# A change to a kernel

A Trainium2 kernel in raw Bass. Each change is traced through the code before it is run; then its result is given, and at the end why.

## The inputs

From the reference program:

~~~python
D_MODEL = 1024
BATCH = 1
SEQ = 256
DEPTH = 2
N_META = 16
CHUNK = 128
PAD = CHUNK
ROPE_THETA = 10000.0
EPS = 1e-6
LB_FLOOR = 1e-30
RET_HEADS = 4
RET_DK = 128
RET_DV = 256
HG_HEADS = 8
HG_DK = 128
HG_DV = 128
DA_HEADS = 8
DA_DH = 64
DA_DV = 2 * DA_DH
N_BRANCH = 3
BRANCH_WIDTH = 1024
D_FF = 2816
CONV_W = 3
Q_BLOCK = 128
MASK_VALUE = -1e30
RET_QK_W = RET_HEADS * RET_DK
RET_V_W = RET_HEADS * RET_DV
HG_K_W = HG_HEADS * HG_DK
HG_V_W = HG_HEADS * HG_DV
DA_QK_W = DA_HEADS * 2 * DA_DH
DA_V_W = DA_HEADS * DA_DV
IN_SPLITS = (RET_QK_W, RET_QK_W, RET_V_W, RET_V_W, HG_K_W, HG_K_W, HG_V_W, HG_V_W, DA_QK_W, DA_QK_W, DA_V_W, N_BRANCH * D_MODEL)
IN_WIDTH = sum(IN_SPLITS)
F32 = jnp.float32
N_EVEN = (DEPTH + 1) // 2
N_ODD = DEPTH // 2
MEM_LEN = 256
NORM_EPS = 1e-6
MLA_HEADS = 8
MLA_NOPE = 64
MLA_ROPE = 32
MLA_QK = MLA_NOPE + MLA_ROPE
MLA_V = 64
MLA_Q_RANK = 384
MLA_KV_RANK = 256
ROPE_BASE = 10000.0
RW_HEADS = 8
RW_HEAD = 64
RW_DIM = RW_HEADS * RW_HEAD
def setup_inputs(seed=0):
    out = dict(first_inputs(seed))
    for name, value in second_inputs(seed + 1).items():
        if name != "x":
            out[name + "_2"] = value
    return out
def setup_inputs(seed=0):
    import zlib
    import numpy as np
    out = dict(_drawn_inputs(seed))
    spreads = {}
    factors = {'da_subln_g': 2.749,
     'ffn_conv_b': 3.36,
     'mla_q_norm_2': 6.647,
     'mla_kv_norm_2': 3.754,
     'mla_q_hnorm_2': 7.172,
     'mla_k_hnorm_2': 7.194,
     'rw_a0_2': 2.961,
     'rw_ln_b_2': 6.118,
     'ssm_conv_b_2': 3.108,
     'xa_norm_x_2': 7.274,
     'xa_norm_mem_2': 5.133,
     'xa_q_hnorm_2': 8.0,
     'xa_k_hnorm_2': 6.944}
    for name, (base, spread) in spreads.items():
        noise = np.random.default_rng([zlib.crc32(name.encode()), seed]).standard_normal(out[name].shape)
        drawn = base * np.exp(spread * noise) if base else spread * noise
        out[name] = __import__('jax').numpy.asarray(drawn.astype(out[name].dtype))
    for name, factor in factors.items():
        out[name] = (out[name] * factor).astype(out[name].dtype)
    return out
~~~

## The kernel

This version passes the check below. Parts that the changes do not touch are left out, as marked.

~~~python
import math
from contextlib import ExitStack
import numpy as np
import concourse.bass as bass
from concourse import mybir
F32 = mybir.dt.float32
F32R = mybir.dt.float32r
I32 = mybir.dt.int32
U8 = mybir.dt.uint8
ALU = mybir.AluOpType
ACT = mybir.ActivationFunctionType
X = mybir.AxisListType.X
P = 128
NT = 272
NM = 16
PW = 25300
NS = 256
MLT, ADD, SUB, MAX, MIN = ALU.mult, ALU.add, ALU.subtract, ALU.max, ALU.min
TOK = [(0, 16), (16, 128), (144, 128)]
def vec_plan():
    names = []
    for li in range(2):
# ... lines 23 to 28 left out
    at, plan = 0, {}
# ... lines 30 to 33 left out
CONSTS = [("ident", 128), ("ones", 128), ("bones", 128), ("p1", 128), ("p2", 128), ("p3", 128), ("neg", 128),
          ("c1", NT), ("s1", NT), ("c2", NT), ("s2", NT), ("dm", 4 * NT), ("inv3", 1)]
MASKS = 17
def const_plan():
    at, plan = 0, {}
    for n, w in CONSTS:
        plan[n] = (at, w)
        at += w
    return plan, at
class Queue:
    def __init__(self, name, sem, chain):
        self.name, self.sem, self.chain, self.n, self.items = name, sem, chain, 0, []
    def __call__(self, fn, *waits, inc=True):
        w = [x for x in flat(waits)]
        if self.chain and self.n:
            w.append((self.sem, self.n))
        self.items.append((w, fn, self.sem if inc else None, 1))
        if inc:
            self.n += 1
        return (self.sem, self.n)
    @property
    def t(self):
        return (self.sem, self.n)
    def dma(self, out, in_, sem, *waits):
        self.items.append((list(flat(waits)), lambda e: e.dma_start(out, in_), sem, 16))
    def emit(self, eng):
        seen = {}
        for waits, fn, sem, by in self.items:
            for s, v in waits:
                if v > seen.get(id(s), 0):
                    eng.wait_ge(s, v)
                    seen[id(s)] = v
            ins = fn(eng)
            if sem is not None:
                ins.then_inc(sem, by)
def flat(x):
    for y in x:
        if y is None:
            continue
        if isinstance(y, list):
            yield from flat(y)
        else:
            yield y
def bc(ap, n):
    return ap.unsqueeze(len(ap.shape)).broadcast_to(list(ap.shape) + [n])
def build(nc, A, out_ap):
    plan = []
    with ExitStack() as ctx:
        _build(nc, A, out_ap, ctx, "l_", None, plan)
    with ExitStack() as ctx:
        _build(nc, A, out_ap, ctx, "", plan, [])
def _build(nc, A, out_ap, ctx, tag, blocks, seen_blocks):
    def sb(name, shape, dt=F32):
        return ctx.enter_context(nc.sbuf_tensor(tag + name, shape, dt))
    def sem(name):
        return ctx.enter_context(nc.semaphore(tag + name))
    PE = Queue("tensor", sem("s_pe"), False)
    V = Queue("vector", sem("s_v"), True)
    S = Queue("scalar", sem("s_a"), True)
    G = Queue("gpsimd", sem("s_g"), True)
    SY = Queue("sync", sem("s_sy"), False)
    NRAW, NHL = 3, 3
    raw = [sb(f"raw{i}", [P, 2048]) for i in range(NRAW)]
    rsem = [sem(f"s_raw{i}") for i in range(NRAW)]
    WH = [sb(f"wh{i}", [P, 1024], F32R) for i in range(NHL)]
    WL = [sb(f"wl{i}", [P, 1024], F32R) for i in range(NHL)]
    XH, XL = sb("xh", [P, 8, NT], F32R), sb("xl", [P, 8, NT], F32R)
# ... lines 101 to 107 left out
    TB = sb("tb", [P, 2, NT])
    lam_in = TB[:, :, :].rearrange("p a b -> p (a b)")[:, 0:512]
    rs = sb("rs", [P, 2, NT])
    BX = SQ = sb("bx", [P, 4, NT])
    RSb = sb("rsb", [P, 2 * 656])
    PB = sb("pbuf", [P, 2, 2 * NT])
    lbt = sb("lbt", [P, 6, 8])
    with nc.sbuf_tensor(tag + "pool", [P, PW], F32) as POOL:
        pass
    with nc.sbuf_tensor(tag + "hidh", [P, 22, NT], F32R) as HIDH, nc.sbuf_tensor(tag + "hidl", [P, 22, NT], F32R) as HIDL:
        pass
    with nc.sbuf_tensor(tag + "below", [P, 8192], F32), nc.sbuf_tensor(tag + "x2h", [P, 8, NS], F32R) as X2H, \
            nc.sbuf_tensor(tag + "x2l", [P, 8, NS], F32R) as X2L:
        pass
    def pv(at, shape, parts=P):
        n = int(np.prod(shape))
        assert at + n <= PW, (at, shape)
        v = POOL[0:parts, at:at + n]
        if len(shape) == 2:
            v = v.rearrange("p (a b) -> p a b", b=shape[1])
        if len(shape) == 3:
            v = v.rearrange("p (a b c) -> p a b c", b=shape[1], c=shape[2])
        return v
    banks = [ctx.enter_context(nc.psum_tensor(f"{tag}pb{i}", [P, 512], F32)) for i in range(8)]
    bfree = [None] * 8
    pnext = [0]
    def C(n, a=0, b=None):
        at, w = cplan[n]
        return cst[:, at + a:at + (w if b is None else b)]
    def vc(n, j=0, rows=(0, P)):
        at, w = plan[n]
        return vec[rows[0]:rows[1], at + j:at + j + 1]
# ... lines 140 to 142 left out
    def load(dst, src):
        S.dma(dst, src, s_in)
        nin[0] += 16
# ... lines 146 to 150 left out
    IN = (s_in, nin[0])
# ... lines 152 to 155 left out
    ONE = sm[:, 62:63]
    V(lambda e: e.memset(ONE, 1.0))
    V(lambda e: e.tensor_copy(msk[:, :, :], POOL[:, 2200:2200 + MASKS * P].rearrange("p (a b) -> p a b", b=P)), IN)
    rsfree = [None, None]
    bxfree = sqfree = [None] * 4
    tbfree = [None, None]
    def mm(out, l, r, a, z, *w, inc=None):
        return PE(lambda e: e.matmul(out, lhsT=l, rhs=r, start=a, stop=z, skip_group_check=True),
                  *w, inc=z if inc is None else inc)
    def tr(out, i, idn, *w, inc=True):
        return PE(lambda e: e.transpose(out, i, idn), *w, inc=inc)
    spent = [0.0]
    def width(o):
        n_ = 1
        for x in o.shape[1:]:
            n_ *= x
        return n_
    def cost(Q, o, times=1):
        spent[0] += (0.25 + width(o) / 1200) if Q is S else (0.13 + times * width(o) / 960)
    table = [None]
    def tables(f):
        if f in (ACT.Exp, ACT.Ln):
            if table[0] != "ln_exp":
                S.items.append(([], lambda e: e.preload_act_table_set("natural_log_exp_and_others"), None, 0))
                table[0] = "ln_exp"
        elif f in (ACT.Sigmoid, ACT.Sin):
            table[0] = "other"
    def tt(Q, o, a, b, op, *w):
        cost(Q, o)
        return Q(lambda e: e.tensor_tensor(o, a, b, op), *w)
    def ts(Q, o, a, s1, op0, s2=None, op1=None, *w):
        cost(Q, o)
        if op1 is None:
            return Q(lambda e: e.tensor_scalar(o, a, s1, None, op0), *w)
        return Q(lambda e: e.tensor_scalar(o, a, s1, s2, op0, op1), *w)
    def stt(o, a, s, b, op0, op1, *w):
        cost(V, o)
        return V(lambda e: e.scalar_tensor_tensor(out=o, in0=a, scalar=s, in1=b, op0=op0, op1=op1), *w)
    def act(o, i, f, *w, scale=1.0, bias=0.0, acc=None):
        tables(f)
        cost(S, o)
        if acc is None:
            return S(lambda e: e.activation(o, i, f, bias=bias, scale=scale), *w)
        return S(lambda e: e.activation(o, i, f, bias=bias, scale=scale, accum_out=acc), *w)
    def cp(Q, o, i, *w):
        cost(Q, o)
        if Q is S:
            return S(lambda e: e.activation(o, i, ACT.Copy), *w)
        return Q(lambda e: e.tensor_copy(o, i), *w)
    def rcp(o, i, *w):
        cost(V, o, 6)
        return V(lambda e: e.reciprocal(o, i), *w)
    def sigm(o, i, *w, scale=1.0):
        if scale < 0:
            t = ts(V, o, i, 44.0, MIN, None, None, *w)
        else:
            t = ts(V, o, i, -44.0, MAX, None, None, *w)
        act(o, o, ACT.Exp, t, scale=-scale)
        act(o, o, ACT.Ln, bias=ONE[0:o.shape[0]])
        return act(o, o, ACT.Exp, scale=-1.0)
    def rsqrt_mean(dst, src, n, eps, *w):
        act(dst, src, ACT.Ln, *w, scale=1.0 / n, bias=eps)
        return act(dst, dst, ACT.Exp, scale=-0.5)
    class Norm:
        def __init__(self, src, n, kt=8):
            self.src, self.n, self.kt, self.done, self.pending = src, n, kt, 0, []
        def push(self, k, w):
            sq = SQ[:, k % 4, 0:self.n]
            t = act(sq, self.src[:, k, :], ACT.Square, w, sqfree[k % 4])
            self.pending.append((k, sq, t))
        def sum(self, keep=0):
            while len(self.pending) > keep:
                k, sq, t = self.pending.pop(0)
                m = mm(banks[7][:, 0:self.n], C("ones"), sq, self.done == 0, self.done == self.kt - 1,
                       t, bfree[7] if self.done == 0 else None, inc=True)
                sqfree[k % 4] = m
                self.done += 1
                self.last = m
        def finish(self, dst, gname, w=None):
            self.sum()
            assert self.done == self.kt
            n_ = self.n
            t = rsqrt_mean(rs[:, 0, 0:n_], banks[7][:, 0:n_], self.kt * P, EPS6, self.last, V.t)
            bfree[7] = t
            out = []
            for k in range(self.kt):
                x = BX[:, k % 4, 0:n_]
                q = stt(x, self.src[:, k, :], vc(gname, k), rs[:, 0, 0:n_], MLT, MLT, t, bxfree[k % 4])
                out.append(split_x(k, x, n_, q, w))
                bxfree[k % 4] = out[-1]
            rsfree[0] = V.t
            return out
    def split_x(k, x, n_, *w, to=None):
        hi, lo = to or (XH, XL)
        a = act(hi[:, k, 0:n_], x, ACT.Copy, *w)
        return tt(V, lo[:, k, 0:n_], x, hi[:, k, 0:n_].bitcast(F32), SUB, a)
    def norm_now(src, n_, dst, gname, w):
        nm = Norm(src, n_)
        for k in range(8):
            nm.push(k, w)
            nm.sum(1)
        return nm.finish(dst, gname, w)
    pieces = []
    for bi, (src, kn, cn) in enumerate(blocks or []):
        pieces += [(bi, o, kn) for o in range(0, cn, P)]
    last_piece = {bi: i for i, (bi, _, _) in enumerate(pieces)}
    hlfree = [None] * NHL
    parted = []
    sent = [0]
    def send(bi):
        src, kn, cn = blocks[bi]
        i = bi % NRAW
        w_ = parted[last_piece[bi - NRAW]] if bi >= NRAW else (IN if bi == 0 else None)
        SY.dma(raw[i][:, 0:kn * cn].rearrange("p (k c) -> p k c", c=cn), src, rsem[i], w_)
    def part(upto):
        while len(parted) <= min(upto, len(pieces) - 1):
            g = len(parted)
            bi, o, kn = pieces[g]
            while sent[0] <= bi + NRAW - 1 and sent[0] < len(blocks) and (
                    sent[0] < NRAW or last_piece[sent[0] - NRAW] < g):
                send(sent[0])
                sent[0] += 1
            i, cn = bi % NRAW, blocks[bi][2]
            src = raw[i][:, 0:kn * cn].rearrange("p (k c) -> p k c", c=cn)[:, :, o:o + P]
            hi = WH[g % NHL][:, 0:kn * P].rearrange("p (k c) -> p k c", c=P)
            lo = WL[g % NHL][:, 0:kn * P].rearrange("p (k c) -> p k c", c=P)
            landed = (rsem[i], 16 * (bi // NRAW + 1))
            a = S(lambda e, hi=hi, src=src: e.activation(hi, src, ACT.Copy), landed, hlfree[g % NHL])
            parted.append(G(lambda e, lo=lo, src=src, hi=hi: e.tensor_tensor(lo, src, hi.bitcast(F32), SUB), a))
    taken = [0, 0]
    def take(Wv, k0, kn, c0, cn):
        seen_blocks.append((Wv[:, k0:k0 + kn, c0:c0 + cn], kn, cn))
        if blocks is not None:
            assert blocks[taken[0]][1:] == (kn, cn)
        taken[0] += 1
    def piece():
        g = taken[1]
        taken[1] += 1
        if blocks is not None:
            part(g + NHL - 1)
        return g, parted[g] if blocks is not None else None
    credit = [0.0]
    def step(bg, budget=None):
        if bg is None:
            return False
        credit[0] = min(credit[0], 0.0) + (1e9 if budget is None else budget)
        while credit[0] > 0:
            at_ = spent[0]
            try:
                next(bg)
            except StopIteration:
                credit[0] = 0.0
                return False
            credit[0] -= spent[0] - at_ + 0.05
            if budget is None:
                credit[0] = 0.0
        return True
    def project(W, KT, c0, cn, places, rhs, n, w, evac, bg=None, budget=None):
        Wv = W.rearrange("(k p) c -> p k c", p=P)
        chunks = [(k0, min(8, KT - k0)) for k0 in range(0, KT, 8)]
        bank = []
        for _ in places:
            bank.append(pnext[0] % 3)
            pnext[0] += 1
        for k0, kn in chunks:
            take(Wv, k0, kn, c0, cn)
        for k0, kn in chunks:
            for mi, place in enumerate(places):
                g, there = piece()
                b = bank[mi]
                o = banks[b][:, 0:n]
                hi, lo = WH[g % NHL], WL[g % NHL]
                for k in range(kn):
                    kk = k0 + k
                    xh, xl = rhs(kk)
                    wk = w[kk] if isinstance(w, list) and len(w) == KT else w
                    c = slice(k * P, (k + 1) * P)
                    mm(o, hi[:, c], xh, kk == 0, False, there, wk, bfree[b] if kk == 0 else None)
                    mm(o, hi[:, c], xl, False, False)
                    last = mm(o, lo[:, c], xh, False, kk == KT - 1, inc=k == kn - 1)
                hlfree[g % NHL] = last
                if k0 + kn == KT:
                    bfree[b] = evac(place, o, last)
                step(bg, 2.3 * kn / 8)
    def drain(bg):
        while step(bg):
            pass
    def copier(dst, w=None):
        turn = [0]
        def f(place, o, t):
            turn[0] += 1
            return cp(S if turn[0] % 2 else V, dst(place), o, t, w)
        return f
    def both():
        return [V.t, S.t]
    def linear(W, KT, c0, cn, rhs, n, w, evac, bg=None, base=0):
        for a in range(0, cn, 256):
            c = min(256, cn - a)
            project(W, KT, c0 + a, c, [base + (a + o) // P for o in range(0, c, P)], rhs, n, w, evac, bg)
    def token_major(dst, toks, n, w=None):
        pend = []
        def flush():
            while pend:
                j, x, t = pend.pop()
                b = pnext[0] % 3
                pnext[0] += 1
                o = 0
                outs = []
                for i, (t0, tn) in enumerate(toks):
                    m = tr(banks[b][0:tn, o:o + P], x[:, t0:t0 + tn], ident, t, bfree[b])
                    outs.append((i, tn, o))
                    o += P
                tbfree[j % 2] = m
                Q = S if j % 2 else V
                for i, tn, o in outs:
                    bfree[b] = cp(Q, dst[0:tn, i, j * P:(j + 1) * P], banks[b][0:tn, o:o + P], m, w)
        def f(place, o, t):
            flush()
            x = TB[:, place % 2, 0:n]
            r = cp(V if place % 2 else S, x, o, t, tbfree[place % 2])
            pend.append((place, x, r))
            return r
        f.flush = flush
        return f
    def linear_t(W, KT, c0, cn, rhs, n, w, dst, toks, bg=None, free=None):
        f = token_major(dst, toks, n, free)
        linear(W, KT, c0, cn, rhs, n, w, f, bg)
        f.flush()
    def attention(heads, maps, kd, qf, kf, vf, qtiles, ktiles, causal, ev, bufs, w, obase, lam=None, W3=None, bk=(3, 4, 5, 6, 7)):
        units = [(hh, qi) for hh in range(heads) for qi in range(len(qtiles))]
        e_dim = vf(0, 0).shape[1]
        nq_all = sum(q[1] for q in qtiles)
        pfree = [None, None]
# ... lines 389 to 391 left out
        for u in range(len(units) + 1):
            if u < len(units):
                hh, qi = units[u]
                q0, nq, nk = qtiles[qi]
                b0 = bk[0:maps] if u % 2 == 0 or maps == 2 else (bk[1],)
                ms = []
                for m in range(maps):
                    B = banks[b0[m]]
                    t = mm(B[0:nq, 0:nk], qf(hh, m)[:, q0:q0 + nq], kf(hh, m)[:, 0:nk], True, not causal,
                           w, bfree[b0[m]])
                    if causal:
                        t = mm(B[0:nq, nk - nq:nk], C("ident")[0:nq, 0:nq], C("neg")[0:nq, 0:nq], False, True)
                    ms.append((B, t))
                pb = bufs["P"][u % 2]
                st = sm[:, 32 + 8 * (u % 2):40 + 8 * (u % 2)]
# ... lines 407 to 423 left out
            if pend:
# ... lines 425 to 427 left out
                B = banks[bk[2]]
# ... lines 429 to 442 left out
                if qi == len(qtiles) - 1:
                    O = banks[bk[3 + hh % 2]]
# ... lines 445 to 459 left out
    tt(V, lbt[:, 0, :], vec[:, p1:p1 + 8], vec[:, p0:p0 + 8], SUB, IN)
    def logsig(dst, src, tmp, *w):
        a = act(tmp, src, ACT.Abs, *w)
        act(tmp, tmp, ACT.Exp, scale=-1.0)
        a = act(tmp, tmp, ACT.Ln, bias=ONE)
        return stt(dst, src, 0.0, tmp, MIN, SUB, a, *w)
# ... lines 466 to 485 left out
    PBV = [PB[:, i, :].rearrange("p (m k) -> p m k", m=2) for i in range(2)]
    class Off:
        def __init__(self, base, q0):
            self.base, self.q0 = base, q0
        def __getitem__(self, key):
            r, c = key
            return self.base[r, c.start - self.q0:c.stop - self.q0]
    def wts(q0s, sizes):
        out = []
        for i in range(2):
            o, row = 656 * i, []
            for q0, n in zip(q0s, sizes):
                row.append(Off(RSb[:, o:o + n], q0))
                o += n
            out.append(row)
        return out
    def rope(dst, src, perm, cc, ss, scale, w, bank, j, n=NT, rows=P):
        B = banks[bank]
        tmp = BX[0:rows, j, 0:n]
        t = mm(B[0:rows, 0:n], C(perm)[0:rows, 0:rows], src, True, True, w, bfree[bank])
        t = stt(tmp, B[0:rows, 0:n], scale, ss, MLT, MLT, t, bxfree[j])
        bfree[bank] = t
        stt(dst, src, scale, cc, MLT, MLT, w)
        bxfree[j] = tt(V, dst, dst, tmp, ADD)
        return bxfree[j]
    def rms_out(src, k, n, feat, bank, w, q, onesm=None, rows=P, eps=EPS6):
# ... lines 512 to 523 left out
    HQ, HK, HC = pv(0, [8, NT]), pv(2176, [8, NT]), pv(4352, [8, NT])
    WK = [pv(6528, [4, NT]), pv(7616, [4, NT])]
# ... lines 526 to 528 left out
    HV = pv(9216, [3, 1024])
    DV = pv(12288, [3, 1024])
    DQ, DK = pv(15360, [8, NT]), pv(17536, [8, NT])
    RQ, RK = pv(19712, [4, NT]), pv(20800, [4, NT])
    BH = pv(21888, [8, NT])
    MG = pv(0, [24, NT])
    HGR = pv(6528, [8, NT])
    RV = HV
    DO = DQ
    YB = pv(6528, [8, NT])
    RO = pv(12288, [8, NT])
    RG = DK
    LA = float(np.log(np.float32(1e-30)))
    def halves(x, t0, s, i):
        return x[:, :, t0:NT].rearrange("p h (b two s) -> p h b two s", two=2, s=s)[:, :, :, i, :]
# ... lines 544 to 577 left out
    def hgrn(li, w):
# ... lines 579 to 581 left out
        for half in range(2):
# ... lines 583 to 587 left out
            for lv in range(10):
                Wk = WK[lv % 2]
                if lv < 8:
# ... lines 591 to 598 left out
                    L = R = Wk
                    yield
                elif lv == 8:
# ... lines 602 to 607 left out
                    L = R = Wk
                else:
                    L, R = k_, q_
                    t = kdone
                if lv <= 6 or lv == 9:
                    mi = lv if lv <= 6 else 7
                    for (ti, (t0_, tn), at) in ((1, TOK[1], AT1), (2, TOK[2], AT2), (0, TOK[0], AT0)):
                        if ti == 0 and lv in (4, 5, 6):
                            continue
                        B = 3 + ti
# ... lines 618 to 629 left out
                else:
                    for hd in range(4):
                        B = 6 + hd // 2
# ... lines 633 to 638 left out
                yield
            atd = both()
            for hd in range(4):
                hh = 4 * half + hd
                b = 6 + hd % 2
                O = banks[b]
# ... lines 645 to 649 left out
                a = rms_out(lambda j: O[:, 0:NT], 1, NT, 128, 3, m, 0)
                bfree[b] = rsfree[0] = tt(V, BH[:, hh, :], O[:, 0:NT], rs[:, 0, :], MLT, a)
                yield
            atfree = m
    def retention(w):
        for hh in range(4):
            for buf in (RQ, RK):
                t = rope(buf[:, hh, :], buf[:, hh, :], "p1", C("c1"), C("s1"), 1.0, w, 3, 0)
            yield
            ps = []
            for ti, (t0, tn) in enumerate(TOK):
                B = banks[4 + ti]
                nq = NT - t0
                m = mm(B[0:tn, 0:nq], RK[:, hh, t0:t0 + tn], RQ[:, hh, t0:NT], True, True, t, bfree[4 + ti])
                o = (0, 272, 528)[ti]
                st = RSb[0:tn, o:o + nq]
                at, _ = cplan["dm"]
                dmv = cst[0:tn, at + hh * NT:at + hh * NT + nq]
                bfree[4 + ti] = tt(V, st, B[0:tn, 0:nq], dmv, MLT, m, PE.t if ti == 0 else None)
                ps.append(st)
            tv = V.t
            for e2 in range(2):
                bi = (7, 3)[e2]
                O = banks[bi]
                c = hh * 256 + e2 * 128
                for ti, (t0, tn) in enumerate(TOK):
                    m = mm(O[:, t0:NT], RV[0:tn, ti, c:c + P], ps[ti], ti == 0, ti == 2, tv, w, bfree[bi])
                bfree[bi] = cp(S, RO[:, 2 * hh + e2, :], O[:, 0:NT], m, w)
            a = rms_out(lambda j: RO[:, 2 * hh + j, :], 2, NT, 256, 4, S.t, 0)
            for e2 in range(2):
                rsfree[0] = tt(V, RO[:, 2 * hh + e2, :], RO[:, 2 * hh + e2, :], rs[:, 0, :], MLT, a)
            yield
    def diff_attn(li, w):
# ... lines 683 to 688 left out
        def ev(hh, o, t):
            a = rms_out(lambda j: o, 1, NT, 128, 5, t, 1)
            g = sm[:, 8 * li + 3:8 * li + 4]
            rsfree[1] = stt(DO[:, hh, :], o, g, rs[:, 1, :], MLT, MLT, a)
            return rsfree[1]
        yield from attention(
            8, 2, 64, lambda hh, m: DQ[64 * m:64 * m + 64, hh, :], lambda hh, m: DK[64 * m:64 * m + 64, hh, :],
            lambda hh, ki: DV[0:TOK[ki][1], ki, hh * P:(hh + 1) * P], [(144, 128, 272), (16, 128, 144), (0, 16, 16)],
            TOK, True, ev, {"P": PBV, "wT": wts([0, 16, 144], [272, 256, 128])}, [tr_, w, PE.t], lambda hh: 0,
            lam=lamv[li])
    def glu(w1, half, n, w, conv=None):
        GT, FT = pv(12000, [2, NT]), pv(12544, [4, NT])
        ff = [0]
        def taps(o, t, ch, dsts):
            cw, cb = conv
            t = act(dsts, o, ACT.Identity, t, scale=vc(cw, 3 * ch + 2), bias=vc(cb, ch))
            stt(dsts[:, 1:n], o[:, 0:n - 1], vc(cw, 3 * ch + 1), dsts[:, 1:n], MLT, ADD, t)
            return stt(dsts[:, 2:n], o[:, 0:n - 2], vc(cw, 3 * ch), dsts[:, 2:n], MLT, ADD)
        def tmp():
            ff[0] += 1
            return FT[:, ff[0] % 4, 0:n]
        def gate(place, o, t):
            g = GT[:, place % 2, 0:n]
            if conv:
                src = tmp()
                r = f = taps(o, t, place, src)
            else:
                src, f, r = o, t, None
            s_ = tmp()
            a = act(s_, src, ACT.Sigmoid, f, V.t)
            q = tt(V, g, src, s_, MLT, a)
            return r or q
        def val(place, o, t):
            g = GT[:, place % 2, 0:n]
            x = tmp()
            if conv:
                r = taps(o, t, half // P + place, x)
                q = tt(V, x, x, g, MLT)
            else:
                q = r = tt(V, x, o, g, MLT, t)
            return [r, split_x(place, x, n, q, to=(HIDH, HIDL))] and r
        for a in range(0, half, 256):
            c = min(256, half - a)
            js = [(a + o) // P for o in range(0, c, P)]
            project(w1, 8, a, c, js, rhs_n(n), n, w, gate)
            project(w1, 8, half + a, c, js, rhs_n(n), n, w, val)
        return V.t
    def rhs_n(n):
        return lambda k: (XH[:, k, 0:n], XL[:, k, 0:n])
    def add_to_h(n, nm):
        def f(place, o, t):
            nm.sum(1)
            r = tt(V, h[:, place, 0:n], h[:, place, 0:n], o, ADD, t)
            nm.push(place, r)
            return r
        return f
    names = (("rq", 512), ("rk", 512), ("rv", 1024), ("rg", 1024), ("hq", 1024), ("hf", 1024), ("hi", 1024),
             ("hg", 1024), ("dq", 1024), ("dk", 1024), ("dv", 1024), ("mg", 3072))
    at, off = {}, 0
    for nme, wd in names:
        at[nme] = off
        off += wd
    rhs = rhs_n(NT)
    def to(buf, w=None):
        return copier(lambda j: buf[:, j, :], w)
    d = norm_now(h, NT, None, "nm0", [IN])
    for li in range(2):
        W = A["w_in"][li]
        start = [V.t, PE.t, S.t] if li else None
        linear(W, 8, at["hf"], 1024, rhs, NT, d, to(HK, start))
        gp = hgrn_prep(li, both())
        linear(W, 8, at["hq"], 1024, rhs, NT, d, to(HQ), bg=gp)
        linear_t(W, 8, at["hi"], 1024, rhs, NT, d, HV, TOK, bg=gp)
        drain(gp)
        g1 = hgrn(li, both())
        linear(W, 8, at["dq"], 1024, rhs, NT, d, to(DQ), bg=g1)
        linear(W, 8, at["dk"], 1024, rhs, NT, d, to(DK), bg=g1)
        linear_t(W, 8, at["dv"], 1024, rhs, NT, d, DV, TOK, bg=g1)
        linear(W, 8, at["rq"], 512, rhs, NT, d, to(RQ), bg=g1)
        linear(W, 8, at["rk"], 512, rhs, NT, d, to(RK), bg=g1)
        drain(g1)
        hgd = [V.t, S.t, PE.t]
        g2 = diff_attn(li, hgd)
        linear(W, 8, at["hg"], 1024, rhs, NT, d, to(HGR, hgd), bg=g2)
        linear_t(W, 8, at["rv"], 1024, rhs, NT, d, RV, TOK, bg=g2, free=hgd)
        linear(W, 8, at["mg"], 3072, rhs, NT, d, to(MG, hgd), bg=g2)
        drain(g2)
        w2 = [V.t, S.t, PE.t]
        act(RO, HGR, ACT.Sigmoid, w2)
        for j in (16, 0, 8):
            g3 = act(MG[:, j:j + 8, :], MG[:, j:j + 8, :], ACT.Sigmoid)
        tt(V, HGR, HGR, RO, MLT, g3)
        g4 = tt(V, BH, BH, HGR, MLT)
        g5 = retention([w2, g4])
        linear(W, 8, at["rg"], 1024, rhs, NT, d, to(RG, w2), bg=g5)
        def branch(n_, src, first, bg, w):
            ws = [split_x(k, src[:, k, :], NT, w, PE.t) for k in range(8)]
            def ev_y(place, o, t):
                y = YB[:, place, :]
                if first:
                    return tt(V, y, o, MG[:, 8 * n_ + place, :], MLT, t, g3, w2)
                x = BX[:, 1, :]
                r = tt(V, x, o, MG[:, 8 * n_ + place, :], MLT, t, bxfree[1])
                bxfree[1] = tt(V, y, y, x, ADD)
                return r
            linear(A["w_branch"][li, n_], 8, 0, 1024, rhs, NT, ws, ev_y, bg=bg)
        branch(2, DO, True, g5, w2)
        branch(1, BH, False, g5, g4)
        drain(g5)
        for q in range(2):
            qs = slice(4 * q, 4 * q + 4)
            t = tt(V, RO[:, qs, :], RO[:, qs, :], RG[:, qs, :], MLT, S.t)
            a = act(RG[:, qs, :], RG[:, qs, :], ACT.Sigmoid, t)
            tt(V, RG[:, qs, :], RO[:, qs, :], RG[:, qs, :], MLT, a)
        branch(0, RG, False, None, V.t)
        ws = [split_x(k, YB[:, k, :], NT, V.t, PE.t) for k in range(8)]
        nm = Norm(h, NT)
        linear(A["w_out"][li], 8, 0, 1024, rhs, NT, ws, add_to_h(NT, nm))
        d = nm.finish(None, f"nf{li}", PE.t)
        t = glu(A["w_ffn_in"][li], 2816, NT, d, conv=(f"cw{li}", f"cb{li}"))
        nm = Norm(h if li == 0 else h[:, :, NM:NT], NT if li == 0 else NS)
        linear(A["w_ffn_out"][li], 22, 0, 1024, lambda k: (HIDH[:, k, :], HIDL[:, k, :]), NT, t, add_to_h(NT, nm))
        if li == 0:
            d = nm.finish(None, "nm1", PE.t)
    n = NS
# ... lines 814 to 817 left out
    for k in range(8):
        stt(H2[:, k, :], h[:, k, NM:NT], vc("nfin", k), rs[:, 0, 0:n], MLT, MLT, t, PE.t)
    cp(V, h[:, :, 0:n], H2)
    MEM = pv(PW - 2048, [8, NS])
# ... lines 822 to 828 left out
    UQ, UKV, LW = pv(13312, [3, 768]), pv(15616, [2, 1024]), pv(21504, [1024])
# ... lines 830 to 834 left out
    SW = (s_w, 80)
# ... lines 836 to 838 left out
    ts(V, T3[:, :], C3[:, :], float(1 / (2 * np.pi)), MLT, 12582912.0, ADD)
    ts(V, T3[:, :], T3[:, :], 12582912.0, SUB)
    c1 = 6.28125
    c2 = float(np.float32(np.round((2 * np.pi - c1) * 2 ** 21) / 2 ** 21))
# ... lines 843 to 846 left out
    act(S3[:, :], C3[:, :], ACT.Sin, V.t)
    act(C3[:, :], C3[:, :], ACT.Sin, scale=0.5)
    act(C3[:, :], C3[:, :], ACT.Square)
    ts(V, C3[:, :], C3[:, :], -2.0, MLT, 1.0, ADD, S.t)
# ... lines 851 to 859 left out
    def headnorm(src, dst, rows, feat, gain, w, q, bank, onesm=None, extra=1.0):
        a = rms_out(lambda j: src, 1, n, feat, bank, w, q, rows=rows, onesm=onesm)
        g = gain
        stt(dst, src, g, rs[0:rows, q, 0:n], MLT, MLT, a, w)
        rsfree[q] = V.t
        if extra != 1.0:
            ts(V, dst, dst, extra, MLT)
        return V.t
    def cross(i, nm):
        K_, V_, Q_, O_ = pv(2048, [4, NS]), pv(3072, [2, 512]), pv(4096, [4, NS]), pv(5120, [4, NS])
        wm = []
        for k in range(8):
            x = BX[:, k % 2, 0:n]
            t = ts(V, x, MEM[:, k, :], vc(f"xm{i}", k), MLT, None, None, V.t, PE.t, bxfree[k % 2])
            wm.append(split_x(k, x, n, t, PE.t))
            bxfree[k % 2] = wm[-1]
        def evk(place, o, t):
            return headnorm(o, K_[:, place, :], P, 128, vc(f"xk{i}"), t, place % 2, 3)
        linear(A["xa_wkv"][i], 8, 0, 512, rh, n, wm, evk)
        linear_t(A["xa_wkv"][i], 8, 512, 512, rh, n, wm, V_, TK2)
        d = nm.finish(None, f"xn{i}", PE.t)
        def evq(place, o, t):
            return headnorm(o, Q_[:, place, :], P, 128, vc(f"xq{i}"), t, place % 2, 3, extra=128 ** -0.5)
        linear(A["xa_wq"][i], 8, 0, 512, rh, n, d, evq)
        def ev(hh, o, t):
            return cp(S, O_[:, hh, :], o, t)
        g = attention(4, 1, 128, lambda hh, m: Q_[:, hh, :], lambda hh, m: K_[:, hh, :],
                      lambda hh, ki: V_[:, ki, hh * P:(hh + 1) * P], [(128, 128, 256), (0, 128, 256)], TK2, False, ev,
                      {"P": PBV, "wT": wts([0, 0], [256, 256])}, [V.t, S.t, PE.t], lambda hh: 0)
        drain(g)
        nm = Norm(h[:, :, 0:n], n)
        ws = [split_x(k, O_[:, k, :], n, both(), PE.t) for k in range(4)]
        linear(A["xa_wo"][i], 4, 0, 1024, rh, n, ws, add_to_h(n, nm))
        return nm
    def ffn(i, nm):
        d = nm.finish(None, f"fn{i}", PE.t)
        t = glu(A["ffn_w13"][i], 2816, n, d)
        nm = Norm(h[:, :, 0:n], n)
        if i == 1:
            nm.push = lambda k, w: None
            nm.sum = lambda keep=0: None
        linear(A["ffn_w2"][i], 22, 0, 1024, lambda k: (HIDH[:, k, 0:n], HIDL[:, k, 0:n]), n, t, add_to_h(n, nm))
        return nm
    w = [V.t, PE.t, S.t]
    d = norm_now(h[:, :, 0:n], n, None, "evn", w)
    CL = pv(0, [5, NS])
    CN = pv(1280, [5, NS])
    QH, KH, VH = pv(2560, [8, NS]), pv(4608, [8, NS]), pv(6656, [2, 512])
    MO = pv(7680, [8, NS])
    RR = pv(9728, [14, NS])
    WI = A["ev_w_in"]
    def ev_c(place, o, t):
        if place == 5:
            for hh in range(8):
                r = cp(V, KH[64:96, hh, :], o[64:96, :], t)
            return r
        return cp(S, CL[:, place, :], o, t)
    linear(WI, 8, 0, 640, rh, n, d, ev_c)
    project(WI, 8, 576, 128, [5], rh, n, d, ev_c)
    for (a0_, k_, gn, feat) in ((0, 3, "qn", 384), (3, 2, "kvn", 256)):
# ... lines 920 to 925 left out
        for k in range(k_):
            stt(CN[:, a0_ + k, :], CL[:, a0_ + k, :], vc(gn, k), rs[:, 0, 0:n], MLT, MLT, t)
    cnd = V.t
    def ev_rw(place, o, t):
        return cp(S if place % 2 else V, RR[:, place, :], o, t)
# ... lines 931 to 949 left out
    def mla_prep():
        w = both()
        for hh in range(8):
            for dst, gn, sc in ((QH, "qh", 96 ** -0.5), (KH, "kh", 1.0)):
                x = dst[0:96, hh, :]
                headnorm(x, x, 96, 96, vc(gn, 0, (0, 96)), w, 0, 4)
                rope(x, x, "p3", C3[:, :], S3[:, :], sc, V.t, 3, 0, n=n, rows=96)
            yield
    def ev_m(hh, o, t):
        r0 = 64 * (hh % 2)
        return cp(S, MO[r0:r0 + 64, hh // 2, :], o, t)
    def mla():
        yield from mla_prep()
        yield from attention(8, 1, 96, lambda hh, m: QH[0:96, hh, :], lambda hh, m: KH[0:96, hh, :],
                             lambda hh, ki: VH[:, ki, 64 * hh:64 * hh + 64], [(128, 128, 256), (0, 128, 128)], TK2, True,
                             ev_m, {"P": PBV, "wT": wts([0, 128], [256, 128])}, [V.t, S.t, PE.t],
                             lambda hh: 64 * (hh % 2))
# ... lines 967 to 972 left out
        tmp = BX[:, j % 4, 0:n]
# ... lines 974 to 977 left out
    XW, XG = RR[:, 12, :], RR[:, 13, :]
    CW, AA, GG, KK = pv(13312, [4, NS]), pv(14336, [4, NS]), pv(15360, [4, NS]), pv(16384, [4, NS])
# ... lines 980 to 999 left out
    TMP = pv(0, [4, NS])
# ... lines 1001 to 1003 left out
        V(lambda e, j=j: e.tensor_tensor_scan(CW[:, j, :], ONE.broadcast_to([P, n]), TMP[:, j, :], 0.0, MLT, ADD))
# ... lines 1005 to 1018 left out
    AR = pv(17408, [4, 512]).rearrange("p j (c x t) -> p j c x t", c=2, x=2)
    BT, KT_ = pv(19456, [4, NS]), pv(20480, [4, NS])
    VT = pv(21504, [2, 512])
    TK_ = pv(14336, [2, 512])
    UU = pv(7168, [1, 512])
    WW = pv(12800, [512])
    SS = lam_in[:, 0:256].rearrange("p (j v) -> p j v", j=4)
    EP, EM, EA = pv(1024, [4, NS]), pv(2048, [4, NS]), pv(3072, [4, NS])
# ... lines 1027 to 1054 left out
    for i, src in enumerate((BT, KT_)):
# ... lines 1056 to 1058 left out
    LR = pv(0, [8, 512])
    XX, XT, YY = pv(4096, [8, P]), pv(5120, [8, P]), pv(6144, [8, P])
    t = V(lambda e: e.memset(LR, 0.0), both())
    YO = pv(16384, [4, NS])
    for c in range(2):
# ... lines 1064 to 1093 left out
        for lv in range(1, 7):
            ys = []
            for q in range(2):
                hs = slice(4 * q, 4 * q + 4)
                B = 3 + q
# ... lines 1099 to 1103 left out
            for q in range(2):
                hs = slice(4 * q, 4 * q + 4)
                if lv < 6:
                    B = 5
# ... lines 1108 to 1158 left out
    for j in range(4):
# ... lines 1160 to 1163 left out
        a = rms_out(lambda jj: y, 1, n, 64, 4, V.t, 0, onesm=C("bones"), eps=EPSL)
        stt(y, y, vc("lng", j), rs[:, 0, 0:n], MLT, MLT, a)
        stt(T0_, R_[:, j, :], vc("rk", j), K1[:, j, :], MLT, MLT, PE.t)
        rsfree[0] = V.t
        m = mm(banks[3][:, 0:n], C("bones"), T0_, True, True, V.t)
        bfree[3] = tt(V, T1_, banks[3][:, 0:n], V1[:, j, :], MLT, m)
        stt(y, y, vc("lnb", j), T1_, ADD, ADD)
        tt(V, MO[:, 4 + j, :], y, GG[:, j, :], MLT)
    nm = Norm(h[:, :, 0:n], n)
    ws = [split_x(k, MO[:, k, :], n, both(), PE.t) for k in range(8)]
    linear(A["ev_w_out"], 8, 0, 1024, rh, n, ws, add_to_h(n, nm))
    nm = ffn(0, cross(0, nm))
    d = nm.finish(None, "odn", PE.t)
    Z, XC, BC = pv(0, [16, NS]), pv(4096, [16, NS]), pv(8192, [8, NS])
    CB = pv(10240, [4, 384])
    XTK = pv(11776, [2, 2048])
    DT, CUM = pv(15872, [NS], 32), pv(16128, [NS], 32)
    DTT, CUT = pv(16384, [2, 32]), pv(16448, [2, 32])
    MR = [pv(16512 + 384 * i, [384]) for i in range(4)]
    ER = [pv(18048 + 384 * i, [384]) for i in range(4)]
    WO = A["od_w_in"]
    def ev_dt(place, o, t):
        cp(V, CUM, o[96:128, :], t)
        t = ts(V, CUM, CUM, vc("sdt", 0, (0, 32)), ADD)
        r = t
        act(DT, CUM, ACT.Abs, t)
        act(DT, DT, ACT.Exp, scale=-1.0)
        a = act(DT, DT, ACT.Ln, bias=ONE[0:32])
        stt(DT, CUM, 0.0, DT, MAX, ADD, a)
        act(sm[0:32, 52:53], vc("sal", 0, (0, 32)), ACT.Exp, V.t)
        ts(V, sm[0:32, 53:54], sm[0:32, 52:53], -1.0, MLT, None, None, S.t)
        ts(V, CUM, DT, sm[0:32, 53:54], MLT)
# ... lines 1196 to 1206 left out
    def ev_x(place, o, t):
        j = place % 2
        dst = XC[:, place, :] if place < 16 else BC[:, place - 16, :]
        c = BX[:, j, 0:n]
        s_ = BX[:, 2 + j, 0:n]
        w4 = lambda q: vc("scw", 4 * place + q)
        ts(V, c, o, w4(3), MLT, vc("scb", place), ADD, t)
        for q in (1, 2, 3):
            r = stt(c[:, q:n], o[:, 0:n - q], w4(3 - q), c[:, q:n], MLT, ADD)
        a = act(s_, c, ACT.Sigmoid, r)
        tt(V, dst, c, s_, MLT, a)
        return r
    linear(WO, 8, 2048 + 2048, 1024, rh, n, d, ev_x, base=16)
    linear(WO, 8, 2048, 2048, rh, n, d, ev_x)
    bcd = both()
    for g in range(4):
        for st in range(2):
# ... lines 1224 to 1232 left out
    for ti in range(2):
        for q in range(4):
# ... lines 1235 to 1237 left out
            bfree[b] = cp(S if q % 2 else V, XTK[:, ti, 512 * q:512 * q + 512], banks[b][:, :], m)
    xtd = both()
    def ssd(w):
        mfree = [None] * 4
        for hh in range(32):
            g = hh // 8
            b = 3 + hh % 2
            E_, M_ = ER[hh % 4], MR[hh % 4]
            m = mm(banks[b][:, 0:n], C("ident")[0:32, hh:hh + 1].broadcast_to([32, P]), CUM, True, True, w, bfree[b])
            ts(V, E_[:, 0:n], banks[b][:, 0:n], CUT[:, 0, hh:hh + 1], SUB, 0.0, MIN, m, w)
            bfree[b] = t = ts(V, E_[:, n:384], banks[b][:, P:n], CUT[:, 1, hh:hh + 1], SUB, 0.0, MIN)
            a = act(E_, E_, ACT.Exp, t)
            stt(M_[:, 0:n], E_[:, 0:n], DTT[:, 0, hh:hh + 1], CB[:, g, 0:n], MLT, MLT, a, mfree[hh % 4])
# ... lines 1251 to 1257 left out
            if hh % 2:
                j = hh // 2
                bfree[bo] = stt(XC[:, j, :], XC[:, j, :], vc("sd", j), banks[bo][:, 0:n], MLT, ADD, m)
            if hh % 2:
                yield
    gs = ssd([cbd, xtd, dtd])
    linear(WO, 8, 0, 2048, rh, n, d, copier(lambda j: Z[:, j, :]), bg=gs)
    drain(gs)
    t = both()
    for j in range(16):
        s_ = BX[:, j % 2, 0:n]
        a = act(s_, Z[:, j, :], ACT.Sigmoid, t, bxfree[j % 2])
        tt(V, s_, s_, Z[:, j, :], MLT, a)
        bxfree[j % 2] = tt(V, XC[:, j, :], XC[:, j, :], s_, MLT)
    t = V.t
    ws = []
    for g in range(4):
        for j in range(4):
            a = act(Z[:, 4 * g + j, :], XC[:, 4 * g + j, :], ACT.Square, t)
        for j in range(4):
            m = mm(banks[3 + g % 2][:, 0:n], C("ones"), Z[:, 4 * g + j, :], j == 0, j == 3, a, bfree[3 + g % 2])
        a = rsqrt_mean(rs[:, g % 2, 0:n], banks[3 + g % 2][:, 0:n], 512, EPS6, m, V.t)
        bfree[3 + g % 2] = a
        for j in range(4):
            k = 4 * g + j
            x = XC[:, k, :]
            t = stt(x, x, vc("sgn", k), rs[:, g % 2, 0:n], MLT, MLT, a)
            ws.append(split_x(k % 8, x, n, t, PE.t, to=(XH, XL) if k < 8 else (X2H, X2L)))
    nm = Norm(h[:, :, 0:n], n)
    linear(A["od_w_out"], 16, 0, 1024, lambda k: (XH[:, k, 0:n], XL[:, k, 0:n]) if k < 8 else
           (X2H[:, k - 8, :], X2L[:, k - 8, :]), n, ws, add_to_h(n, nm))
    ffn(1, cross(1, nm))
    s_o = sem("s_o")
    SY.dma(out_ap.rearrange("p (k t) -> p k t", t=NS), h[:, :, 0:n], s_o, V.t)
    SY.items.append(([(s_o, 16)], lambda e: e.nop(), None, 0))
    if blocks is None:
        return
    block = ctx.enter_context(nc.Block())
    @block.sync
    def _(eng):
        SY.emit(eng)
    @block.tensor
    def _(eng):
        PE.emit(eng)
    @block.vector
    def _(eng):
        V.emit(eng)
    @block.scalar
    def _(eng):
        S.emit(eng)
    @block.gpsimd
    def _(eng):
        G.emit(eng)
def constants():
    plan, total = const_plan()
    c = np.zeros((P, total), np.float32)
    def put(name, a):
        a = np.asarray(a, np.float32)
        at, w = plan[name]
        c[0:a.shape[0], at:at + a.shape[1]] = a
    i = np.arange(P)
    put("ident", np.eye(P))
    put("ones", np.ones((P, P)))
    put("bones", (i[:, None] // 64 == i[None, :] // 64))
    def perm(size, first, half):
        m = np.zeros((P, P))
        for b in range(first, P if first == 0 else first + size, size):
            for j in range(half):
                m[b + half + j, b + j] = -1
                m[b + j, b + half + j] = 1
        return m
    put("p1", perm(128, 0, 64))
# ... lines 1330 to 1340 left out
    for hh in range(4):
        lg = np.log1p(-2.0 ** (-5.0 - hh))
        dm.append(np.where(gap >= 0, np.exp(lg * np.maximum(gap, 0)), 0.0) * 128 ** -0.5)
    put("dm", np.concatenate(dm, 1))
    inv3 = np.zeros((96, 1), np.float32)
# ... lines 1346 to 1360 left out
def kernel(**inputs):
# ... lines 1362 to 1364 left out
    I = {k: np.asarray(v) for k, v in inputs.items()}
    vplan, nv = vec_plan()
    vec = np.zeros((P, nv), np.float32)
    def put(name, a):
        a = np.asarray(a)
        at, w = vplan[name]
        a = a.reshape(-1, P) if a.size % P == 0 else a.reshape(1, -1)
        vec[0:a.shape[1], at:at + a.shape[0]] = a.T
# ... lines 1373 to 1385 left out
    for name, src in (("evn", "ev_norm_2"), ("qn", "mla_q_norm_2"), ("kvn", "mla_kv_norm_2"), ("qh", "mla_q_hnorm_2"),
                      ("kh", "mla_k_hnorm_2"), ("mu", "rw_mu_2"), ("w0", "rw_w0_2"), ("a0", "rw_a0_2"),
                      ("kk", "rw_k_k_2"), ("ka", "rw_k_a_2"), ("rk", "rw_r_k_2"), ("lng", "rw_ln_g_2"),
                      ("lnb", "rw_ln_b_2"), ("odn", "od_norm_2"), ("scb", "ssm_conv_b_2"), ("sdt", "ssm_dt_bias_2"),
                      ("sal", "ssm_a_log_2"), ("sgn", "ssm_gnorm_2")):
# ... lines 1391 to 1394 left out
    def fold(a):
        return a.T.reshape(8, P, -1).transpose(1, 0, 2).reshape(P, -1)
# ... lines 1397 to 1408 left out
    for name, a in arrays.items():
        a = np.ascontiguousarray(a)
        sent[f"in_{name}"] = a
        A[name] = nc.dram_tensor(f"in_{name}", a.shape, _mybir.dt.from_np(a.dtype), kind="ExternalInput").ap()
    out = nc.dram_tensor("outT", (P, 8 * NS), _mybir.dt.float32, kind="ExternalOutput").ap()
# ... lines 1414 to 1418 left out
~~~

## The check

Each version is built for the chip and then run in the instruction-level simulator with its race detector on. The run must end, and the outputs must be finite and agree with the reference within bounds. A version can fail by a data race, a semaphore race, a deadlock, NaN or inf, wrong values, a read of memory that it has not written, or a refusal by the build. The simulator fills memory that was never written with NaN and refuses most reads of bytes that still belong to an earlier tile.

## Change 1, to the kernel above

~~~diff
--- before.py
+++ after.py
@@ -241,14 +241,32 @@
             for k in range(self.kt):
                 x = BX[:, k % 4, 0:n_]
                 q = stt(x, self.src[:, k, :], vc(gname, k), rs[:, 0, 0:n_], MLT, MLT, t, bxfree[k % 4])
+                rsfree[0] = q
                 out.append(split_x(k, x, n_, q, w))
                 bxfree[k % 4] = out[-1]
-            rsfree[0] = V.t
+            flush_x()
             return out
     def split_x(k, x, n_, *w, to=None):
+        flush_x()
         hi, lo = to or (XH, XL)
+        tok = []
         a = act(hi[:, k, 0:n_], x, ACT.Copy, *w)
-        return tt(V, lo[:, k, 0:n_], x, hi[:, k, 0:n_].bitcast(F32), SUB, a)
+        late.append((tok, lo[:, k, 0:n_], x, hi[:, k, 0:n_].bitcast(F32), a))
+        return tok
+    late = []
+    def flush_x():
+        while late:
+            tok, lo, x, hi, a = late.pop(0)
+            tok.append(tt(V, lo, x, hi, SUB, a))
+    def split_all(src, n_, *w):
+        kt, out = src.shape[1], []
+        hk = kt // 2
+        acts = []
+        for k in range(0, kt, hk):
+            acts.append(act(XH[:, k:k + hk, 0:n_], src[:, k:k + hk, :], ACT.Copy, *w))
+        for i, k in enumerate(range(0, kt, hk)):
+            out += [tt(V, XL[:, k:k + hk, 0:n_], src[:, k:k + hk, :], XH[:, k:k + hk, 0:n_].bitcast(F32), SUB, acts[i])] * hk
+        return out
     def norm_now(src, n_, dst, gname, w):
         nm = Norm(src, n_)
         for k in range(8):
@@ -295,6 +313,7 @@
             part(g + NHL - 1)
         return g, parted[g] if blocks is not None else None
     credit = [0.0]
+    ended = set()
     def step(bg, budget=None):
         if bg is None:
             return False
@@ -304,6 +323,7 @@
             try:
                 next(bg)
             except StopIteration:
+                if blocks is not None and id(bg) not in ended: ended.add(id(bg)); print("  ended at", taken[1])
                 credit[0] = 0.0
                 return False
             credit[0] -= spent[0] - at_ + 0.05
@@ -338,8 +358,10 @@
                     bfree[b] = evac(place, o, last)
                 step(bg, 2.3 * kn / 8)
     def drain(bg):
+        a_ = spent[0]
         while step(bg):
             pass
+        if blocks is not None: print("drain", round(spent[0] - a_, 1), "at piece", taken[1])
     def copier(dst, w=None):
         turn = [0]
         def f(place, o, t):
@@ -697,8 +719,13 @@
             TOK, True, ev, {"P": PBV, "wT": wts([0, 16, 144], [272, 256, 128])}, [tr_, w, PE.t], lambda hh: 0,
             lam=lamv[li])
     def glu(w1, half, n, w, conv=None):
-        GT, FT = pv(12000, [2, NT]), pv(12544, [4, NT])
+        GT, FT = pv(12000, [2, NT]), pv(12544, [6, NT])
         ff = [0]
+        rest = []
+        def second():
+            flush_x()
+            while rest:
+                rest.pop(0)()
         def taps(o, t, ch, dsts):
             cw, cb = conv
             t = act(dsts, o, ACT.Identity, t, scale=vc(cw, 3 * ch + 2), bias=vc(cb, ch))
@@ -706,32 +733,43 @@
             return stt(dsts[:, 2:n], o[:, 0:n - 2], vc(cw, 3 * ch), dsts[:, 2:n], MLT, ADD)
         def tmp():
             ff[0] += 1
-            return FT[:, ff[0] % 4, 0:n]
+            return FT[:, ff[0] % 6, 0:n]
         def gate(place, o, t):
             g = GT[:, place % 2, 0:n]
-            if conv:
-                src = tmp()
-                r = f = taps(o, t, place, src)
-            else:
-                src, f, r = o, t, None
-            s_ = tmp()
-            a = act(s_, src, ACT.Sigmoid, f, V.t)
-            q = tt(V, g, src, s_, MLT, a)
-            return r or q
+            if not conv:
+                s_ = tmp()
+                a = act(s_, o, ACT.Sigmoid, t, V.t)
+                q = tt(V, g, o, s_, MLT, a)
+                second()
+                return q
+            src = tmp()
+            f = taps(o, t, place, src)
+            second()
+            def fin():
+                s_ = tmp()
+                a = act(s_, src, ACT.Sigmoid, f)
+                tt(V, g, src, s_, MLT, a)
+            rest.append(fin)
+            return f
         def val(place, o, t):
             g = GT[:, place % 2, 0:n]
             x = tmp()
             if conv:
                 r = taps(o, t, half // P + place, x)
+                second()
                 q = tt(V, x, x, g, MLT)
             else:
                 q = r = tt(V, x, o, g, MLT, t)
-            return [r, split_x(place, x, n, q, to=(HIDH, HIDL))] and r
+                second()
+            rest.append(lambda: split_x(place, x, n, q, to=(HIDH, HIDL)))
+            return r
         for a in range(0, half, 256):
             c = min(256, half - a)
             js = [(a + o) // P for o in range(0, c, P)]
             project(w1, 8, a, c, js, rhs_n(n), n, w, gate)
             project(w1, 8, half + a, c, js, rhs_n(n), n, w, val)
+        second()
+        flush_x()
         return V.t
     def rhs_n(n):
         return lambda k: (XH[:, k, 0:n], XL[:, k, 0:n])
@@ -782,7 +820,7 @@
         g5 = retention([w2, g4])
         linear(W, 8, at["rg"], 1024, rhs, NT, d, to(RG, w2), bg=g5)
         def branch(n_, src, first, bg, w):
-            ws = [split_x(k, src[:, k, :], NT, w, PE.t) for k in range(8)]
+            ws = split_all(src, NT, w, PE.t)
             def ev_y(place, o, t):
                 y = YB[:, place, :]
                 if first:
@@ -801,7 +839,7 @@
             a = act(RG[:, qs, :], RG[:, qs, :], ACT.Sigmoid, t)
             tt(V, RG[:, qs, :], RO[:, qs, :], RG[:, qs, :], MLT, a)
         branch(0, RG, False, None, V.t)
-        ws = [split_x(k, YB[:, k, :], NT, V.t, PE.t) for k in range(8)]
+        ws = split_all(YB, NT, V.t, PE.t)
         nm = Norm(h, NT)
         linear(A["w_out"][li], 8, 0, 1024, rhs, NT, ws, add_to_h(NT, nm))
         d = nm.finish(None, f"nf{li}", PE.t)
@@ -873,6 +911,7 @@
             t = ts(V, x, MEM[:, k, :], vc(f"xm{i}", k), MLT, None, None, V.t, PE.t, bxfree[k % 2])
             wm.append(split_x(k, x, n, t, PE.t))
             bxfree[k % 2] = wm[-1]
+        flush_x()
         def evk(place, o, t):
             return headnorm(o, K_[:, place, :], P, 128, vc(f"xk{i}"), t, place % 2, 3)
         linear(A["xa_wkv"][i], 8, 0, 512, rh, n, wm, evk)
@@ -888,7 +927,7 @@
                       {"P": PBV, "wT": wts([0, 0], [256, 256])}, [V.t, S.t, PE.t], lambda hh: 0)
         drain(g)
         nm = Norm(h[:, :, 0:n], n)
-        ws = [split_x(k, O_[:, k, :], n, both(), PE.t) for k in range(4)]
+        ws = split_all(O_, n, both(), PE.t)
         linear(A["xa_wo"][i], 4, 0, 1024, rh, n, ws, add_to_h(n, nm))
         return nm
     def ffn(i, nm):
@@ -1170,7 +1209,7 @@
         stt(y, y, vc("lnb", j), T1_, ADD, ADD)
         tt(V, MO[:, 4 + j, :], y, GG[:, j, :], MLT)
     nm = Norm(h[:, :, 0:n], n)
-    ws = [split_x(k, MO[:, k, :], n, both(), PE.t) for k in range(8)]
+    ws = split_all(MO, n, both(), PE.t)
     linear(A["ev_w_out"], 8, 0, 1024, rh, n, ws, add_to_h(n, nm))
     nm = ffn(0, cross(0, nm))
     d = nm.finish(None, "odn", PE.t)
@@ -1283,6 +1322,7 @@
             x = XC[:, k, :]
             t = stt(x, x, vc("sgn", k), rs[:, g % 2, 0:n], MLT, MLT, a)
             ws.append(split_x(k % 8, x, n, t, PE.t, to=(XH, XL) if k < 8 else (X2H, X2L)))
+    flush_x()
     nm = Norm(h[:, :, 0:n], n)
     linear(A["od_w_out"], 16, 0, 1024, lambda k: (XH[:, k, 0:n], XL[:, k, 0:n]) if k < 8 else
            (X2H[:, k - 8, :], X2L[:, k - 8, :]), n, ws, add_to_h(n, nm))
~~~

### Trace

1. The diff, hunk by hunk.
 - `Norm.finish`: `rsfree[0] = q` on every trip, and `flush_x()` at the end.
 - `split_x`: the S copy to `hi` stays in place. The V subtraction to `lo` goes into `late`, and the returned `tok` list is filled by `flush_x`.
 - `split_all`: two wide S copies into XH and two wide V subtractions into XL.
 - `step`, `drain`: `ended` and prints, host only.
 - `glu`: FT grows from 4 to 6 slots, and `rest`/`second` delay work. The conv sigmoid loses its `V.t` wait.
 - `branch`, w_out, `cross` xa_wo and ev_w_out use `split_all`.
 - `cross` wm and the od tail gain `flush_x()`.

2. `Norm.finish`. Can an empty `tok` be consumed as a wait? Trip k=0 appends tok0, and trip k=1 calls `split_x`, whose first line flushes tok0. Trip k=4 waits `bxfree[0]`, which is tok0 and already holds a token. That trip's V write to BX slot 0 follows the k=0 subtraction, which waited for the S copy that reads BX slot 0; V is chained. At k=7 the closing `flush_x()` fills the last list before `d` reaches `linear`. `q` at k=7 is the last reader of rs on V, so `rsfree[0]` is right. Closed.

3. `lo` destinations. Does the late subtraction lack the wait on PE's old reads of XL? It waits `a`, and `a` waited `*w`, which carries PE.t. Closed by `a = act(hi[:, k, 0:n_], x, ACT.Copy, *w)`.

4. `cross` wm and the od tail. In `cross`, k=2 rewrites BX slot 0; tok0 was flushed at k=1, ahead of that `ts` on V. The added `flush_x()` fills tok7 before `linear`. In the tail, 16 splits are issued and the last is flushed before `nm = Norm(...)`. `mm` flattens its waits at call time, so the lists are full by then. Closed.

5. `split_all`. For kt=8, hk=4, the copies cover tiles 0–3 and 4–7, and `out` is 4+4 tokens; for O_, kt=4 gives 2+2. `len(w) == KT` holds, so `wk = w[kk]` picks the token of the right half. Operands are SBUF only, on S and V. Each subtraction waits its own copy, and that copy waited the producers and PE.t. Closed.

6. FT space: 12544 + 6·272 = 14176, under PW = 25300. HIDH and HIDL take 2·22·272 = 11968 words, below GT at 12000. The second-stage loads at 13312 are issued in lines partly left out; the old FT already ended at 13632, past their start.

7. `glu` with conv, run by hand. `ff` starts at 0 and `tmp` picks `ff % 6`. G is a gate place, V a val place.
 - G0: FT1. `second()` does nothing; fin0 is queued.
 - G1: FT2; then fin0 takes FT3 for s_ and its product q0 is issued on V.
 - V0: FT4, taps; then fin1 takes FT5 and q1 is issued; then `tt(V, x, x, g)` on FT4. Split V0 is queued.
 - V1: FT0, taps; then split V0 issues its S copy from FT4, and lo0 goes into `late`. Then the product on FT0; split V1 is queued.
 - G2: FT1 (ff=7), taps; `second()` flushes lo0 onto V, which reads FT4, then issues split V1's S copy. fin2 is queued.
 - G3: FT2 (8), taps; flush lo1, reading FT0; then fin2 takes FT3 (9).
 - V2: FT4 (ff=10). `taps` begins with `t = act(dsts, o, ACT.Identity, t, ...)`, an S write of FT4.

8. Early slots. Is G2's S write of FT1 ordered after q0's read? Split V0's S copy waited the V0 product, which follows q0 and q1 on chained V. Yes; the same covers G3's FT2 and fin2's FT3.

9. Is V2's S write of FT4 ordered after lo0's read of FT4 on V? The write's own waits are the S chain and PE's `t`.
 - S chain: the S operations before it that wait on V are split V1's copy, which waits the V1 product, and fin2's `act(s_, src, ACT.Sigmoid, f)`, which waits f of G2. Let G2's second tap be V count c. lo0 is flushed straight after it, so lo0 is c+1. S has waited only for c.
 - The next S wait on V is fin3, on G3's taps, which lie past c+1. But fin3 runs inside V2's `second()`, after V2's Identity has been queued. It comes one operation late.

10. Could PE's token carry it? Banks rotate through three: with G0 on relative bank 0, G1 is 1, V0 is 2, V1 is 0, G2 is 1, G3 is 2 and V2 is 0. V2's first matmul waits `bfree` of bank 0, left by V1, which is V1's second tap `r`. That is before lo0. G3's matmul waited V0's tap, G2's waited G1's. The `wk` waits are the old norm tokens.

11. Could the weight path carry it? `part` puts an S copy waiting on the DMA and on `hlfree` (a PE token), then a G subtraction waiting on S. `send` waits a G token. None waits on a V count in this phase, and `step` gets bg=None. No edge reaches c+1.

12. The removed wait: the old gate had `a = act(s_, src, ACT.Sigmoid, f, V.t)`. In the new `fin` a V.t would have named lo1 and everything before it, lo0 included, ahead of V2's write. The conv branch drops it; the non-conv branch keeps it.

13. Does it recur? V3 takes ff=12, FT0, whose last reader is lo1, flushed just after G3's taps. S has by then waited fin3's f, G3's second tap, again one count short. G4 takes FT1, read last by q2, and split V2's S copy waits a product issued after q2. So only the val slots are exposed, from the second block of 256 columns to the last (11 blocks), in both layers.

14. Other `glu` hazards. GT is written and read by V only. HIDH and HIDL indices are distinct per place, and the final `second()` and `flush_x()` finish V20 and V21 before `return V.t`. Without conv, x is written by V and read by S's copy; its lo subtraction is on V before the slot returns six picks later. Closed.

15. Weighing. No deadlock appears: every wait names an earlier-issued operation. The values would probably be right in practice, since lo0 is likely to finish well before V2's matmuls end. But the FT4 write on ScalarE and the FT4 read on VectorE have no semaphore path between them, and the Trainium skill's overview states that engines synchronise only through semaphores. The forecast is a data race in the first conv `glu`. The remaining doubt is whether the detector credits a satisfied wait with increments beyond the count named.

Verdict before the run: it fails with a data race (chance of passing: 27 in 100).

### Result

The version failed with a data race.

~~~text
RaceCondition: Single-core race (core 0)
WRITE(pool) without proper synchronization with prior op READ(pool) which is DVE instruction #664, but this WRITE is only synchronized with DVE instructions through #663.
Prior Instruction I-22089 : DVE TensorTensor wait:S[s_v]>=663 out=[dt.float32r@hidl_set:[[5984, 128], [1, 272]]] in=[dt.float32@pool_set+13632:[[25300, 128], [1, 272]], dt.float32@hidh_set:[[5984, 128], [1, 272]]] op=AluOpType.subtract  update:S[s_v]++1
Current Instruction I-28970 : ACT Activation wait:S[s_a]>=511 out=[dt.float32@pool_set+13632:[[25300, 128], [1, 272]]] in=[dt.float32@pb1_set:[[512, 128], [1, 272]], dt.float32@vec_set+172:[[681, 128], [1, 1]], dt.float32@vec_set+90:[[681, 128], [1, 1]], 0] func=ActivationFunctionType.Identity  update:S[s_a]++1
~~~

## Trying a fix

Step 9 found this fault and step 12 the lost wait. The message's READ, #664, is lo0 on `hidl`; its WRITE is V2's Identity at pool 13632 = 12544 + 4·272, slot FT4, synchronized only through #663, the second tap of G2.

~~~diff
--- before.py
+++ after.py
@@ -748,5 +748,5 @@
             def fin():
                 s_ = tmp()
-                a = act(s_, src, ACT.Sigmoid, f)
+                a = act(s_, src, ACT.Sigmoid, f, V.t)
                 tt(V, g, src, s_, MLT, a)
             rest.append(fin)
~~~

At G3, `second()` flushes lo1 before fin2, so fin2's `V.t` covers both lo0 and lo1. The scalar queue is chained, so the later Identity writes of FT4 by V2 and FT0 by V3 inherit it, and later blocks repeat the order. The token names vector work already queued, none of which needs the new Sigmoid, so no cycle arises. No space changes. What remains is a later fault hidden by this one, perhaps in a left-out line. Chance of passing: 87 in 100.

The patched version passed the check.

The run confirms the missing order; the patched version was not run on a chip. The patch cures the fault but orders more than needed: the Sigmoid for G2 also waits for the taps of G3 and for lo1, which it does not read. Another place to mend is `taps`, whose Identity could wait for its slot's last reader.

## Why change 1 failed

A write that reuses a slot must be ordered, by its own wait or by a chain of waits, after the slot's last read on another engine. The rule is the message's, and the Trainium skill's overview agrees: engines synchronise only through semaphores. Before the change the subtraction was issued at once, and the gate's `V.t` covered it before reuse. A chip has no order here either, so `x` could be overwritten before `lo` reads it. How often timing would expose that: not run.

The trace in hindsight. The forecast of a data race was right, and steps 7 and 9 decided it. The operand offsets also fit val place 2: ch = 22 + 2 = 24, so 3·24 + 2 = 74 and 24, giving starts 16 and 148, which differ by 132 = 3·44; `vec_plan` is partly left out, so that is an inference.

Step 3 is slightly too broad for XL: the first call, `norm_now(h, NT, None, "nm0", [IN])`, passes no `PE.t`, which is harmless because XL has not been written or read before it. Step 3 does not speak of the split in `val`, which writes HIDL and passes only `q`, not `PE.t`. With conv, its order behind PE's old reads comes through the later matmul that the Identity waits for. The 13312 remark in step 6 leaned on partly omitted lines.

The result settles the detector doubt in step 15: an increment past the count waited for was not credited. The second exposure, step 13's slot 0 at val place 3, was not reported; the patched version covers it through the `V.t` of `fin`.

To carry over. When a change defers the last read of a rotating scratch slot that another engine writes, check that the next write of that slot is ordered after the deferred read, by its own wait or by a chain of waits on a count that includes that read. Check especially when the same change drops a broad wait such as `V.t`.
